# Macaron transformer block with gated convolution, gated sparse attention and RMS norms

A Trainium2 kernel in raw Bass, and a series of changes to it. Each change is traced through the code, then its result is given.

The kernel streams weight groups through four SBUF slots. The sync engine loads `raw`, the scalar engine rounds it to `w_hi`, the vector engine subtracts to get `w_lo`, and the tensor engine multiplies. The semaphores `landed`, `hi_ready`, `lo_ready` and `group_done` carry each group from one engine to the next. Two feed-forward passes enclose a mixer of causal convolution and attention; the mixer's side work hangs on weight-group numbers through `put(c, ...)`, and each engine does it after its own step for that group. PSUM banks used for transposes and small products pass between engines by `full[bank]` and `free[bank]` counts taken from `USE` or `operand_use`. In the convolution, `p_h` holds the gated input by token, the tensor engine transposes it into "cu" banks, `u_operand` copies these to `uT`, and the three taps are accumulated in `p_h` through `cv(c)`.

## The inputs

The reference program's inputs, by name, type and shape:

~~~text
x: float32 [1, 256, 2048]
ffn1_norm: float32 [1, 2048]
ffn1_wg: float32 [1, 2048, 5632]
ffn1_wu: float32 [1, 2048, 5632]
ffn1_wd: float32 [1, 5632, 2048]
mix_norm: float32 [1, 2048]
w_in: float32 [1, 2048, 5680]
conv_w: float32 [1, 3, 1024]
cmp_k_w1: float32 [1, 32, 64, 256]
cmp_k_w2: float32 [1, 256, 64]
cmp_k_pe: float32 [1, 32, 64]
cmp_v_w1: float32 [1, 32, 64, 256]
cmp_v_w2: float32 [1, 256, 64]
cmp_v_pe: float32 [1, 32, 64]
conv_out_norm: float32 [1, 1024]
attn_out_norm: float32 [1, 1024]
w_out: float32 [1, 2048, 2048]
ffn2_norm: float32 [1, 2048]
ffn2_wg: float32 [1, 2048, 5632]
ffn2_wu: float32 [1, 2048, 5632]
ffn2_wd: float32 [1, 5632, 2048]
final_norm: float32 [2048]
~~~

## The kernel

This version passes the check below. Parts that the changes do not touch are left out, as marked.

~~~python
import concourse.bass as bass
from concourse import mybir
from contextlib import ExitStack
F32 = mybir.dt.float32
F32R = mybir.dt.float32r
BF16 = mybir.dt.bfloat16
ALU = mybir.AluOpType
ACT = mybir.ActivationFunctionType
AX = mybir.AxisListType
P = 128
TOK = 256
NT = TOK // P
DM = 2048
FF = 5632
CH = 512
KD = DM // P
KF = FF // P
NFC = FF // CH
NDC = DM // CH
GK = 2
SLOTS = 4
CONV = 1024
CT = CONV // P
HEADS, KV, GRP, HD = 16, 4, 4, 64
CMP_BLOCK, CMP_STRIDE, CMP_HID = 32, 16, 256
NCMP = (TOK - CMP_BLOCK) // CMP_STRIDE + 1
NCP = 16
EPS = 1e-6
BIG = 1e30
JD = KD // GK
JF = KF // GK
JH = CT // GK
FFN_GROUPS = 2 * NFC * JD + NDC * JF
MIX0 = FFN_GROUPS
N_IN = 11
IN_COL = [3072, 3584, 4608, 5120, 4096, 2560, 512, 1536, 0, 1024, 2048]
# ... lines 37 to 47 left out
MIX_ORDER = mixer_order()
AT = {key: MIX0 + n for n, key in enumerate(MIX_ORDER)}
FFN0 = [0, MIX0 + len(MIX_ORDER)]
END = FFN0[1] + FFN_GROUPS
OUT0 = AT[("out", 0), 0]
TICK0 = AT[("in", CC_UP), 1]
def started(jb):
    return AT[("in", jb), 0]
def done(*job):
    return max(c for (jb, _), c in AT.items() if jb == job) + 1
GATE_COL = 5632
NG = 3 * HEADS
CONV_K_ORDER = [2, 3, 0, 1]
V_FFN1, V_MIX, V_FFN2, V_CONVW, V_GC, V_GA, V_PEK, V_PEV, NVEC = 0, 16, 32, 48, 72, 80, 88, 104, 120
C_ID, C_CAUSAL, C_CMASK, C_BMASK, C_VALID, C_COS, C_SIN, C_ONE = 0, 128, 256, 288, 292, 294, 422, 550
NCONST = 551
# ... lines 64 to 89 left out
def count(c, i=None, per=0):
    return c if i is None else i * per + c
def build_program(nc, a, out):
    USE, EXTRA, seen = mixer_banks()
    GU_USE = [NDC, seen[4] + NDC]
    XT_USE = {0: 0, 1: NDC + NFC, 2: seen[4]}
    XT_USE5 = {0: 0, 1: NDC + NFC, 2: seen[5]}
    GU_USE5 = [NDC, seen[5] + NDC]
    def operand_use(kind, which, b, n=0, i=None):
        base = {"x": (XT_USE, XT_USE5), "gu": (GU_USE, GU_USE5)}[kind][b][which]
        return base + n, i
# ... lines 101 to 196 left out
    assert at[0] <= qk_at
    at[0] = top
    ident = consts[:, C_ID:C_ID + P]
    cos_t = consts[:, C_COS:C_COS + NT * HD].rearrange("p (t d) -> p t d", t=NT)
    sin_t = consts[:, C_SIN:C_SIN + NT * HD].rearrange("p (t d) -> p t d", t=NT)
    ones = consts[:, C_ONE:C_ONE + 1]
    def cv(c):
        return p_h[:, c % 2, c // 2 * TOK:c // 2 * TOK + TOK]
    def cv_pair(n):
        return p_h[:, :, n * TOK:n * TOK + TOK]
    ctx = ExitStack()
    with ctx:
        ps = ctx.enter_context(nc.psum_tensor("ps", [P, 8, CH], F32))
        sem = lambda n: ctx.enter_context(nc.semaphore(n))
        landed = [sem(f"landed{s}") for s in range(SLOTS)]
        hi_ready = sem("hi_ready")
# ... lines 213 to 242 left out
        gates_scaled = sem("gates_scaled")
        gate_w_hi = sem("gate_w_hi")
        gate_w_lo = sem("gate_w_lo")
        gates_exp = sem("gates_exp")
        mins_ready = sem("mins_ready")
        u_ready = sem("u_ready")
        tap0_ready = sem("tap0_ready")
        conv_ready = sem("conv_ready")
        ysq_ready = sem("ysq_ready")
        ysum_ready = sem("ysum_ready")
        pool_step = sem("pool_step")
        ycT_hi_ready = sem("ycT_hi_ready")
        ycT_lo_ready = sem("ycT_lo_ready")
# ... lines 256 to 272 left out
        def landed_value(c, i=None, per=0):
            extra = sum(AT[("cmp",), j] <= c and AT[("cmp",), j] % SLOTS == c % SLOTS for j in range(JD))
            return count(16 * (c // SLOTS + 1 + extra), i, 16 * per // SLOTS)
        block = ctx.enter_context(nc.Block())
        @block.sync
        def _(sp):
            def load(c, src, i=None, per=0, halves=None):
# ... lines 280 to 284 left out
                else:
                    sp.dma_start(raw[:, s, :, 0:CMP_HID], halves[0]).then_inc(landed[s], 16)
                    sp.dma_start(raw[:, s, :, CMP_HID:CH], halves[1]).then_inc(landed[s], 16)
            def load_x(n):
                sp.dma_start(x[:, :, n * CH:n * CH + CH], x_in[:, :, n * CH:n * CH + CH]).then_inc(x_landed[n], 16)
            def ffn(f):
                c = FFN0[f]
                for j in range(JD):
                    if f == 0 and j % 2 == 0:
                        load_x(j // 2)
                    load(c + j, wg[f][:, GK * j:GK * j + GK, 0:CH])
                c += JD
                with sp.Fori(0, NFC - 1) as i:
                    for j in range(JD):
                        load(c + j, wu[f][:, GK * j:GK * j + GK, bass.ds(i * CH, CH)], i, 2 * JD)
                    for j in range(JD):
                        load(c + JD + j, wg[f][:, GK * j:GK * j + GK, bass.ds(i * CH + CH, CH)], i, 2 * JD)
                c += 2 * JD * (NFC - 1)
                for j in range(JD):
                    load(c + j, wu[f][:, GK * j:GK * j + GK, (NFC - 1) * CH:FF])
                c += JD
                for n in range(NDC):
                    if f == 1 and n == 1:
                        sp.wait_ge(group_done, c)
                        sp.dma_start(g_fin[:, :], a["final_norm"].partition_broadcast(P)).then_inc(g_fin_landed, 16)
                    for j in range(JF):
                        load(c + JF * n + j, wd[f][:, GK * j:GK * j + GK, n * CH:n * CH + CH])
# ... lines 312 to 331 left out
        def _(pool):
# ... lines 333 to 354 left out
            ins.then_inc(masks_ready, 1)
            pool.wait_ge(group_done, MIX0)
            pool.memset(blk_f, 0.0).then_inc(pads_zero, 1)
            ysq = lambda c: uT[:, c:c + 2, 0:TOK]
            pool.wait_ge(ysq_ready, 2)
            pool.tensor_tensor(ysq(4), ysq(4), ysq(6), ALU.add).then_inc(pool_step, 1)
            pool.wait_ge(ysq_ready, 4)
            pool.tensor_tensor(ysq(0), ysq(0), ysq(2), ALU.add).then_inc(pool_step, 1)
            pool.wait_ge(pool_step, 2)
            pool.tensor_tensor(ysq(0), ysq(0), ysq(4), ALU.add).then_inc(ysum_ready, 1)
        @block.tensor
        def _(pe):
            mm = nc.tensor.matmul
            def group(c, i, per, hi, lo, k, banks, first, last, tiles=range(NT), signal=group_done):
                pe.wait_ge(lo_ready, count(c + 1, i, per))
                s = c % SLOTS
# ... lines 371 to 380 left out
                if signal is not None:
                    ins.then_inc(signal, 1)
            def job(c, n, hi, lo, pair, i=None, per=0, after={}, before={}, ends=True):
                for j in range(n):
                    for f in before.get(j, ()):
# ... lines 386 to 389 left out
            def to_bank(bank, n, i=None, per=0):
                if n:
                    pe.wait_ge(free[bank], count(n, i, per))
            def transposes(bank, pieces):
                for o, src in pieces:
                    ins = pe.transpose(ps[:, bank, o:o + P], src, ident)
                ins.then_inc(full[bank], 1)
            def x_transposes(which, n):
                if which == 0:
                    pe.wait_ge(x_landed[n], 16)
                else:
                    pe.wait_ge(resid_done, 2 * (NDC * (1 if which == 1 else 3) - NDC + n + 1))
                for b in range(2):
                    to_bank(4 + b, operand_use("x", which, b, n)[0])
                    transposes(4 + b, [(kk * TOK + t * P, x[:, t, (4 * n + 2 * b + kk) * P:][:, 0:P])
                                       for kk in range(2) for t in range(NT)])
            def x_operand(which, n):
                for b in range(2):
                    pe.wait_ge(free[4 + b], operand_use("x", which, b, n)[0] + 1)
            def gu_transposes(f, n, i=None):
                pe.wait_ge(gu_done, count(2 * (NFC * f + n + 1), i, 2))
                for b in range(2):
                    to_bank(4 + b, operand_use("gu", f, b, n)[0], i, 1)
                    transposes(4 + b, [(kk * TOK + t * P, gu[:, t, (2 * b + kk) * P:][:, 0:P])
                                       for kk in range(2) for t in range(NT)])
            def gu_operand(f, n):
                for b in range(2):
                    pe.wait_ge(free[4 + b], operand_use("gu", f, b, n)[0] + 1)
            def vector_transposes():
                pe.wait_ge(small_landed, 16 * 10)
                pe.transpose(ps[:, 7, 0:NVEC], vec_rows[0:NVEC, :], consts[0:NVEC, 0:NVEC]).then_inc(vecs_full, 1)
            def ffn(f):
                which = 0 if f == 0 else 2
                c = FFN0[f]
                before = {2 * n: [lambda n=n: x_operand(which, n)] for n in range(NDC)}
                if f == 0:
                    x_transposes(0, 0)
                    after = {2 * n - 2: [lambda n=n: x_transposes(0, n)] for n in range(1, NDC)}
                else:
                    after = {3: [lambda: x_transposes(2, NDC - 1)]}
                job(c, JD, hT_hi, hT_lo, 0, after=after, before=before)
                c += JD
                with pe.Fori(0, NFC - 1) as i:
                    job(c, JD, hT_hi, hT_lo, 1, i, 2 * JD)
                    pe.wait_ge(silu_done, count(2 * (NFC * f + 1), i, 2))
                    job(c + JD, JD, hT_hi, hT_lo, 0, i, 2 * JD, after={3: [lambda: gu_transposes(f, 0, i)]})
                c += 2 * JD * (NFC - 1)
                job(c, JD, hT_hi, hT_lo, 1)
                c += JD
                pe.wait_ge(silu_done, 2 * NFC * (f + 1))
                for n in range(NDC):
                    if n == 0:
                        before = {0: [lambda: gu_operand(f, NFC - 2)], JF - 2: [lambda: gu_operand(f, NFC - 1)]}
                        after = {3: [lambda: gu_transposes(f, NFC - 1)]}
                        if f == 0:
                            after[6] = [vector_transposes]
                    else:
                        before = {}
                        if f == 0:
                            after = {3: [lambda: x_transposes(1, n - 1)]}
                        else:
                            after = {3: [lambda: pe.wait_ge(resid_done, 2 * (3 * NDC + n))]}
                    last = f == 1 and n == NDC - 1
                    job(c + JF * n, JF - SLOTS * last, guT_hi, guT_lo, n % 2, before=before, after=after,
                        ends=not last)
                    if last:
                        for t in range(NT):
                            for j in range(JF - SLOTS, JF):
                                ends = j == JF - 1
                                signal = group_done if t == NT - 1 else first_tile_done if ends else None
                                group(c + JF * n + j, None, 0, guT_hi, guT_lo, GK * j, [2, 3], False, ends,
                                      tiles=[t], signal=signal)
# ... lines 462 to 565 left out
            def hid_transposes():
                bank, u = USE["hidT",]
                pe.wait_ge(hid_ready, 1)
                to_bank(bank, u)
                transposes(bank, [(n * P, scr[:, n * P:n * P + P]) for n in range(2)])
# ... lines 571 to 621 left out
                def put(c, *fs):
                    after.setdefault(c, []).extend(fs)
# ... lines 624 to 680 left out
        def _(act):
            steps = [0]
            def seq(ins):
                ins.then_inc(act_step, 1)
                steps[0] += 1
                act.wait_ge(act_step, steps[0])
# ... lines 687 to 689 left out
            def vectors():
                act.wait_ge(vecs_full, 2)
                act.activation(vecs[:, KD:NVEC], ps[:, 7, KD:NVEC], ACT.Copy).then_inc(vecs_ready, 1)
                act.wait_ge(vecs_ready, 2)
            def hi(c, i=None, per=0):
                act.wait_ge(landed[c % SLOTS], landed_value(c, i, per))
                if c >= SLOTS:
                    act.wait_ge(group_done, count(c - SLOTS + 1, i, per))
                act.activation(w_hi[:, c % SLOTS, :, :], raw[:, c % SLOTS, :, :], ACT.Copy).then_inc(hi_ready, 1)
            def job(c, n, i=None, per=0, after={}):
                for j in range(n):
                    hi(c + j, i, per)
                    for f in after.get(j, ()):
                        f()
            def scaled_operand(dst, tile0, vec0, banks):
                for b, (bank, n) in enumerate(banks):
                    act.wait_ge(full[bank], n + 1)
                    for kk in range(2):
                        k = tile0 + 2 * b + kk
                        ins = act.activation(dst[:, k, :], ps[:, bank, kk * TOK:kk * TOK + TOK], ACT.Copy,
                                             scale=vecs[:, vec0 + k:vec0 + k + 1])
                    ins.then_inc(operand_hi, 1)
            def x_operand(which, n):
                vec0 = (V_FFN1, V_MIX, V_FFN2)[which]
                scaled_operand(hT_hi, 4 * n, vec0, [(4 + b, operand_use("x", which, b, n)[0]) for b in range(2)])
# ... lines 715 to 721 left out
            def x_square(phase, n, resid):
                square(phase, n, lambda: act.wait_ge(resid_done, resid))
            def root(phase):
                act.wait_ge(var_done, phase + 1)
                act.activation(var[:, phase, :], var[:, phase, :], ACT.Sqrt).then_inc(root_done, 1)
# ... lines 727 to 740 left out
            def gu_operand(f, n, i=None):
                for b in range(2):
                    act.wait_ge(full[4 + b], count(operand_use("gu", f, b, n)[0] + 1, i, 1))
                    k = 4 * n + 2 * b
                    dst = guT_hi[:, k:k + 2, :] if i is None else guT_hi[:, bass.ds(i * 4 + k, 2), :]
                    act.activation(dst, ps[:, 4 + b, :].rearrange("p (k t) -> p k t", k=2),
                                   ACT.Copy).then_inc(operand_hi, 1)
            def ffn(f):
                c = FFN0[f]
                phase = RS_FFN2 if f else RS_FFN1
                if f == 0:
                    sq = [lambda n=n: square(RS_FFN1, n, lambda: act.wait_ge(x_landed[n], 16)) for n in range(NDC)]
                    x_operand(0, 0)
                    after = {1: [sq[0]], 2: [lambda: x_operand(0, 1)], 3: [sq[1]], 4: [lambda: x_operand(0, 2)],
                             5: [sq[2]], 6: [lambda: x_operand(0, 3), sq[3]],
                             7: [lambda: root(RS_FFN1)]}
                else:
                    after = {1: [lambda: x_square(RS_FFN2, NDC - 1, 6 * NDC)],
                             4: [lambda: root(RS_FFN2)], 5: [lambda: x_operand(2, NDC - 1)]}
                job(c, JD, after=after)
                c += JD
                with act.Fori(0, NFC - 1) as i:
                    job(c, JD, i, 2 * JD, after={1: [lambda: silu_loop(f, c, i)]})
                    job(c + JD, JD, i, 2 * JD, after={5: [lambda: gu_operand(f, 0, i)]})
                c += 2 * JD * (NFC - 1)
                job(c, JD, after={1: [lambda: silu(f, NFC - 1, c)]})
                c += JD
                for n in range(NDC):
                    if n == 0:
                        after = {5: [lambda: gu_operand(f, NFC - 1)]}
                        if f == 0:
                            after[8] = [vectors]
                    elif f == 0:
                        after = {3: [lambda: x_square(RS_MIX, n - 1, 2 * n)], 5: [lambda: x_operand(1, n - 1)]}
                    else:
                        after = {3: [lambda: x_square(RS_FINAL, n - 1, 2 * (3 * NDC + n))]}
                    job(c + JF * n, JF, after=after)
            def silu_loop(f, c, i):
                act.wait_ge(group_done, count(c, i, 2 * JD))
                act.wait_ge(rs_done, (RS_FFN2 if f else RS_FFN1) + 1)
                for b in range(2):
                    base = operand_use("gu", f, b, 0)[0]
                    act.wait_ge(full[4 + b], count(base, i, 1))
                for t in range(NT):
                    act.activation(gu[:, t, :], ps[:, t, :], ACT.Silu,
                                   scale=rs[:, RS_FFN2 if f else RS_FFN1, t:t + 1]).then_inc(silu_done, 1)
            def projected(jb):
                act.wait_ge(group_done, done("in", jb))
                if jb == 0:
                    act.wait_ge(rs_done, RS_MIX + 1)
                if jb == CB_UP:
                    act.wait_ge(blk_lo_ready, 1)
                for t in range(NT):
# ... lines 794 to 797 left out
                    else:
                        buf, half = {KS: (p_kv, 0), KW: (p_kv, 1), KC: (p_kvc, 0), CC_UP: (p_cc, 0), CH_UP: (p_h, 1),
                                     CB_UP: (p_b, 1), CH_LO: (p_h, 0), CB_LO: (p_b, 0)}[jb]
                        dst = buf[:, t, half * CH:half * CH + CH]
                    act.activation(dst, src, ACT.Copy, scale=rs[:, RS_MIX, t:t + 1]).then_inc(proj_done, 1)
            def q_operand(n):
                bank, u = USE["q", n]
                act.wait_ge(full[bank], u + 1)
                act.activation(qT[:, 2 * n:2 * n + 2, :], ps[:, bank, :].rearrange("p (k t) -> p k t", k=2),
                               ACT.Copy, scale=-HD ** -0.5).then_inc(free[bank], 1)
            def kT2_operand(n):
                bank, u = USE["kvd", n]
# ... lines 810 to 813 left out
                act.activation(kT2[HD:P, v, j0:j0 + 2, 0:TOK - 1], src[HD:P, :, 1:TOK],
                               ACT.Copy).then_inc(free[bank], 1)
            def kT_operand(jp):
                bank, u = USE["kT", jp]
                act.wait_ge(full[bank], u + 1)
                act.activation(kT[:, jp, :, :], ps[:, bank, :].rearrange("p (b t) -> p b t", b=2),
                               ACT.Copy).then_inc(free[bank], 1)
            def gate_w_load():
                act.wait_ge(group_done, MIX0)
                act.dma_start(w_gate[:, :, :], w_in[:, :, GATE_COL:GATE_COL + NG]).then_inc(gate_w_landed, 16)
            def gate_weights():
                act.wait_ge(gate_w_landed, 16)
                act.activation(wg_hi[:, :, :], w_gate[:, :, :], ACT.Copy).then_inc(gate_w_hi, 1)
            def gate_rows():
                bank, u = USE["gates",]
                act.wait_ge(full[bank], u + 1)
                act.activation(gT[0:NG, :], ps[0:NG, bank, 0:TOK], ACT.Copy).then_inc(free[bank], 1)
            def blocks_hi():
                act.wait_ge(blk_ready, 1)
                act.activation(blk_hi[:, :, :], blk_f, ACT.Copy).then_inc(blk_hi_ready, 1)
            def gate_exp():
                act.wait_ge(gates_scaled, 1)
                act.activation(den[:, :, :, :], den[:, :, :, :], ACT.Exp, scale=-1.0).then_inc(gates_exp, 1)
            def exps(m):
                t = m // HEADS
# ... lines 839 to 846 left out
                                         accum_out=sums[:, m, br:br + 1])
                ins.then_inc(free[bank], 1)
            def u_operand(n):
                bank, u = USE["cu", n]
                act.wait_ge(full[bank], u + 1)
                if n == 2:
                    act.wait_ge(pads_zero, 2)
                act.activation(uT[:, 2 * n:2 * n + 2, 2:TOK + 2], ps[:, bank, :].rearrange("p (k t) -> p k t", k=2),
                               ACT.Copy).then_inc(free[bank], 1)
                act.wait_ge(free[bank], u + 1)
                for c in (2 * n, 2 * n + 1):
                    act.activation(cv(c), uT[:, c, 0:TOK], ACT.Copy,
                                   scale=vecs[:, V_CONVW + c:V_CONVW + c + 1]).then_inc(tap0_ready, 1)
            def conv_squares(n):
                act.wait_ge(conv_ready, {2: 1, 3: 2, 0: 3, 1: 4}[n])
                act.activation(uT[:, 2 * n:2 * n + 2, 0:TOK], cv_pair(n), ACT.Square).then_inc(ysq_ready, 1)
            def conv_operand(n):
                act.wait_ge(conv_ready, {2: 1, 3: 2, 0: 3, 1: 4}[n])
                for c in (2 * n, 2 * n + 1):
                    act.activation(ycT_hi[:, c, :], cv(c), ACT.Copy,
                                   scale=vecs[:, V_GC + c:V_GC + c + 1]).then_inc(ycT_hi_ready, 1)
            def gelu_copy():
                act.wait_ge(group_done, done("cmp"))
                for v in range(2):
                    ins = act.activation(scr[v * HD:v * HD + HD, 0:CMP_HID],
                                         ps[v * HD:v * HD + HD, 2, v * CMP_HID:(v + 1) * CMP_HID], ACT.Copy)
                ins.then_inc(gelu_in, 1)
            def gelu():
                act.wait_ge(gelu_in, 2)
                act.activation(scr[:, CH:CH + CMP_HID], scr[:, CH:CH + CMP_HID], ACT.Exp,
                               scale=-1.5957691216057308).then_inc(gelu_exp, 1)
            def compressed_exp():
                act.wait_ge(cdiff_ready, 2)
                act.activation(pc[:, :, :, :], pc[:, :, :, :], ACT.Exp, scale=-1.0).then_inc(cexp_ready, 1)
            def compressed_operand(t):
                bank, u = USE["pcT", t]
                act.wait_ge(full[bank], u + 1)
                act.activation(pcT[:, t, :, :], ps[:, bank, 0:TOK].rearrange("p (k t) -> p k t", k=2),
                               ACT.Copy).then_inc(free[bank], 1)
            def att_square():
                act.wait_ge(y_att_ready, 1)
                for t in range(NT):
                    seq(act.activation(junk[:, :], y_att[:, t, :], ACT.Square, accum_out=ssq[:, RS_ATT, t, 0:1]))
                act.sem_inc(ssq_done, 1)
            def att_operand(n):
                scaled_operand(aT_hi, 4 * n, V_GA, [USE["aT", n, b] for b in range(2)])
            def mixer():
                after = {}
                def put(c, *fs):
                    after.setdefault(c, []).extend(fs)
# ... lines 897 to 914 left out
                            put(TICK0 + 2 + m, lambda n=n: u_operand(n))
                        else:
                            put(TICK0 + 3 + m, lambda n=n: conv_squares(n), lambda n=n: conv_operand(n))
                put(started(CB_UP) + 1, blocks_hi)
                o = OUT0
                put(o - 1, lambda: u_operand(0), lambda: u_operand(1))
                put(o + 1, gelu_copy)
                put(o + 3, lambda: conv_operand(0), lambda: conv_operand(1))
                put(o + 4, gelu, lambda: conv_squares(0), lambda: conv_squares(1))
                put(o + 6, lambda: root(RS_CONV))
                put(o + 10, compressed_exp)
                put(o + 12, lambda: compressed_operand(0), lambda: compressed_operand(1))
                put(o + 16, lambda: att_operand(0), lambda: att_operand(1), att_square)
                put(o + 18, lambda: root(RS_ATT))
                for n in range(NDC - 1):
# ... lines 930 to 932 left out
            act.wait_ge(vecs_full, 1)
            act.activation(vecs[:, 0:KD], ps[:, 6, 0:KD], ACT.Copy).then_inc(vecs_ready, 1)
            act.wait_ge(vecs_ready, 1)
            ffn(0)
# ... lines 937 to 946 left out
            for t in range(NT):
# ... lines 948 to 954 left out
                for q in range(2):
                    cols = slice((2 + q) * CH, (3 + q) * CH)
                    act.activation(y_fin[:, t, cols], y_fin[:, t, cols], ACT.Copy,
                                   scale=rs[:, RS_FINAL, t:t + 1]).then_inc(final_act, 1)
        @block.vector
        def _(dve):
            steps = [0]
            def seq(ins):
                ins.then_inc(dve_step, 1)
                steps[0] += 1
                dve.wait_ge(dve_step, steps[0])
            tt = nc.vector.tensor_tensor
            stt = nc.vector.scalar_tensor_tensor
            def lo(c, i=None, per=0):
                dve.wait_ge(hi_ready, count(c + 1, i, per))
                s = c % SLOTS
                tt(w_lo[:, s, :, :], raw[:, s, :, :], w_hi[:, s, :, :].bitcast(F32),
                   ALU.subtract).then_inc(lo_ready, 1)
            def job(c, n, i=None, per=0, after={}):
                for j in range(n):
                    lo(c + j, i, per)
                    for f in after.get(j, ()):
                        f()
            OP_X = {0: 0, 1: 2 * (NDC + NFC), 2: 2 * (NDC + NFC + NDC + 2)}
            OP_GU = [2 * NDC, OP_X[2] + 2 * NDC]
            OP_ATT = 2 * (NDC + NFC + NDC)
            def scaled_operand(hi_t, lo_t, tile0, vec0, banks, op0):
                for b, bank in enumerate(banks):
                    dve.wait_ge(operand_hi, op0 + b + 1)
                    for kk in range(2):
                        k = tile0 + 2 * b + kk
                        ins = stt(out=lo_t[:, k, :], in0=ps[:, bank, kk * TOK:kk * TOK + TOK],
                                  scalar=vecs[:, vec0 + k:vec0 + k + 1], in1=hi_t[:, k, :].bitcast(F32),
                                  op0=ALU.mult, op1=ALU.subtract)
                    ins.then_inc(free[bank], 1)
            def x_operand(which, n):
                vec0 = (V_FFN1, V_MIX, V_FFN2)[which]
                scaled_operand(hT_hi, hT_lo, 4 * n, vec0, (4, 5), OP_X[which] + 2 * n)
            def variance(phase, width, ssq_count, cols=NDC):
                dve.wait_ge(ssq_done, ssq_count)
                if cols > 1:
                    seq(nc.vector.tensor_reduce(var[:, phase, :], ssq[:, phase, :, 0:cols], axis=AX.X, op=ALU.add))
                    src = var[:, phase, :]
                else:
                    src = ssq[:, phase, :, 0]
                nc.vector.tensor_scalar(var[:, phase, :], src, 1.0 / width, EPS, ALU.mult,
                                        ALU.add).then_inc(var_done, 1)
            def inverse_root(phase):
                dve.wait_ge(root_done, phase + 1)
                nc.vector.reciprocal(rs[:, phase, :], var[:, phase, :]).then_inc(rs_done, 1)
                dve.wait_ge(rs_done, phase + 1)
            def up(f, n, done, i=None):
                dve.wait_ge(group_done, count(done, i, 2 * JD))
                dve.wait_ge(silu_done, count(2 * (NFC * f + n + 1), i, 2))
                for t in range(NT):
                    stt(out=gu[:, t, :], in0=ps[:, 2 + t, :], scalar=rs[:, RS_FFN2 if f else RS_FFN1, t:t + 1],
                        in1=gu[:, t, :], op0=ALU.mult, op1=ALU.mult).then_inc(gu_done, 1)
            def gu_operand(f, n, i=None):
                for b in range(2):
                    dve.wait_ge(operand_hi, count(OP_GU[f] + 2 * n + b + 1, i, 2))
                    k = 4 * n + 2 * b
                    sl = slice(k, k + 2) if i is None else bass.ds(i * 4 + k, 2)
                    tt(guT_lo[:, sl, :], ps[:, 4 + b, :].rearrange("p (k t) -> p k t", k=2),
                       guT_hi[:, sl, :].bitcast(F32), ALU.subtract).then_inc(free[4 + b], 1)
            def residual(n, done, pair, scale):
                dve.wait_ge(group_done, done)
                for t in range(NT):
                    xs = x[:, t, n * CH:n * CH + CH]
                    stt(out=xs, in0=ps[:, 2 * pair + t, :], scalar=scale(t), in1=xs,
                        op0=ALU.mult, op1=ALU.add).then_inc(resid_done, 1)
            half = lambda t: 0.5
            def final_gains(n):
                dve.wait_ge(g_fin_landed, 16)
                dve.wait_ge(resid_done, 2 * (3 * NDC + n + 1))
                for t in range(NT):
                    cols = slice(n * CH, n * CH + CH)
                    tt(y_fin[:, t, cols], x[:, t, cols], g_fin[:, cols], ALU.mult).then_inc(xg_ready, 1)
            def ffn(f):
                c = FFN0[f]
                if f == 0:
                    x_operand(0, 0)
                    after = {2: [lambda: x_operand(0, 1)], 4: [lambda: x_operand(0, 2)],
                             6: [lambda: x_operand(0, 3)],
                             7: [lambda: variance(RS_FFN1, DM, NDC), lambda: inverse_root(RS_FFN1)]}
                else:
                    after = {1: [lambda: residual(NDC - 1, FFN0[1], 1, att_scale)],
                             3: [lambda: variance(RS_FFN2, DM, 3 * NDC + 1)],
                             5: [lambda: x_operand(2, NDC - 1)], 6: [lambda: inverse_root(RS_FFN2)]}
                job(c, JD, after=after)
                c += JD
                with dve.Fori(0, NFC - 1) as i:
                    job(c, JD, i, 2 * JD)
                    job(c + JD, JD, i, 2 * JD, after={1: [lambda: up(f, 0, c + JD, i)],
                                                      5: [lambda: gu_operand(f, 0, i)]})
                c += 2 * JD * (NFC - 1)
                job(c, JD)
                c += JD
                for n in range(NDC):
                    if n == 0:
                        after = {1: [lambda: up(f, NFC - 1, c)], 5: [lambda: gu_operand(f, NFC - 1)]}
                    else:
                        after = {1: [lambda: residual(n - 1, c + JF * n, (n - 1) % 2, half)]}
                        if f == 0:
                            after[5] = [lambda: x_operand(1, n - 1)]
                        else:
                            after[5] = [lambda: final_gains(n - 1)]
                    job(c + JF * n, JF, after=after)
# ... lines 1062 to 1080 left out
            def rope_kc(t):
# ... lines 1082 to 1091 left out
                vv = p_kvc[:, t, KV * HD:2 * KV * HD].rearrange("p (h d) -> p h d", d=HD)
                nc.vector.tensor_copy(dst[:, 1, :, :, :], twice(vv)).then_inc(kvd_ready, 1)
                dve.wait_ge(kvd_ready, t + 1)
            def rope_ks(br, t):
# ... lines 1096 to 1108 left out
            def blocks():
                for n in range(4):
                    bank, u = USE["kvd", n]
                    dve.wait_ge(free[bank], u + 1)
                dve.wait_ge(pads_zero, 1)
                for v in range(2):
                    toks = kT2[:, v, :, :].rearrange("p j (n s w) -> p s j n w", s=8, w=2)
                    for h in range(2):
                        pe_col = (V_PEK, V_PEV)[v] + 8 * h
                        o = blk_f[:, 8 * h:8 * h + 8, v * KV * NCP:(v + 1) * KV * NCP].rearrange(
                            "p k (j n) -> p k j n", j=KV)[:, :, :, 0:NCMP]
                        pos = vecs[:, pe_col:pe_col + 8].unsqueeze(2).unsqueeze(3).to_broadcast([P, 8, KV, NCMP])
                        ins = tt(o, toks[:, :, :, h:h + NCMP, 0], pos, ALU.add)
                ins.then_inc(blk_ready, 1)
                dve.wait_ge(blk_ready, 1)
                nc.vector.memset(uT[:, :, 0:2], 0.0).then_inc(pads_zero, 1)
            def gate_weights():
                dve.wait_ge(gate_w_hi, 1)
                tt(wg_lo[:, :, :], w_gate[:, :, :], wg_hi[:, :, :].bitcast(F32), ALU.subtract).then_inc(gate_w_lo, 1)
            def blocks_lo():
                dve.wait_ge(blk_hi_ready, 1)
                tt(blk_lo[:, :, :], blk_f, blk_hi[:, :, :].bitcast(F32), ALU.subtract).then_inc(blk_lo_ready, 1)
            def gates_in():
                bank, u = USE["gatesT",]
# ... lines 1133 to 1140 left out
            def gates_den():
                dve.wait_ge(gates_exp, 1)
                seq(nc.vector.tensor_scalar(den[:, :, :, :], den[:, :, :, :], 1.0, None, ALU.add))
# ... lines 1144 to 1150 left out
            def prob_operand(m):
                t = m // HEADS
                n = 2 * (t + 1) * P
                bank, u = USE["PT", m]
                dve.wait_ge(full[bank], u + 1)
                nc.vector.tensor_copy(probT[:, m % 2, 0:n], ps[:, bank, 0:n]).then_inc(free[bank], 1)
            def weighted(n):
                t, j = divmod(n, KV)
                m = GRP * n
                bank, u = USE["O", n]
                dve.wait_ge(full[bank], u + 1)
                seq(tt(coef[:, :, :], den[:, t, GRP * j:GRP * j + GRP, 1:3], sums[:, m:m + GRP, :], ALU.mult))
                seq(nc.vector.reciprocal(coef[:, :, :], coef[:, :, :]))
                s = scr[:, 0:CH].rearrange("p (h b d) -> p h b d", h=GRP, b=2)
                o = ps[:, bank, :].rearrange("p (h b d) -> p h b d", h=GRP, b=2)
                tt(s, o, coef[:, :, :].unsqueeze(3).to_broadcast([P, GRP, 2, HD]), ALU.mult).then_inc(free[bank], 1)
                dve.wait_ge(free[bank], u + 1)
                seq(tt(y_att[:, t, j * TOK:(j + 1) * TOK].rearrange("p (h d) -> p h d", h=GRP),
                       s[:, :, 0, :], s[:, :, 1, :], ALU.add))
            def conv_input_upper():
                dve.wait_ge(proj_done, 2 * (CH_UP + 1))
                for t in range(NT):
                    xs = p_h[:, t, CH:2 * CH]
                    tt(xs, p_cc[:, t, :], xs, ALU.mult).then_inc(u_ready, 1)
            def conv_input_lower():
                dve.wait_ge(proj_done, 2 * (CH_LO + 1))
                dve.wait_ge(group_done, done("in", CC_LO))
                for t in range(NT):
                    xs = p_h[:, t, 0:CH]
                    stt(out=xs, in0=ps[:, t, :], scalar=rs[:, RS_MIX, t:t + 1], in1=xs, op0=ALU.mult,
                        op1=ALU.mult).then_inc(u_ready, 1)
            def conv_taps(tiles):
                for n in sorted({c // 2 for c in tiles}):
                    bank, u = USE["cu", n]
                    dve.wait_ge(free[bank], u + 1)
                w = lambda tap, c: vecs[:, V_CONVW + tap * CT + c:V_CONVW + tap * CT + c + 1]
                for tap in (1, 2):
                    for c in tiles:
                        if tap == 1:
                            dve.wait_ge(tap0_ready, (c + 4) % CT + 1)
                        ins = stt(out=cv(c), in0=uT[:, c, tap:tap + TOK], scalar=w(tap, c), in1=cv(c),
                                  op0=ALU.mult, op1=ALU.add)
                    seq(ins)
            def conv_gate(n):
                bank, u = USE["cb", n]
                dve.wait_ge(full[bank], u + 1)
                tt(cv_pair(n), ps[:, bank, :].rearrange("p (k t) -> p k t", k=2), cv_pair(n), ALU.mult).then_inc(conv_ready, 1)
                dve.wait_ge(conv_ready, {2: 1, 3: 2, 0: 3, 1: 4}[n])
                dve.sem_inc(free[bank], 1)
            def conv_operand(n):
                for q, c in enumerate((2 * n, 2 * n + 1)):
                    dve.wait_ge(ycT_hi_ready, {2: 0, 3: 2, 0: 4, 1: 6}[n] + q + 1)
                    stt(out=ycT_lo[:, c, :], in0=cv(c), scalar=vecs[:, V_GC + c:V_GC + c + 1],
                        in1=ycT_hi[:, c, :].bitcast(F32), op0=ALU.mult, op1=ALU.subtract).then_inc(ycT_lo_ready, 1)
            def conv_variance():
                bank, u = USE["css",]
                dve.wait_ge(full[bank], u + 1)
                nc.vector.tensor_scalar(var[:, RS_CONV, :], ps[:, bank, 0:NT], 1.0 / CONV, EPS, ALU.mult,
                                        ALU.add).then_inc(var_done, 1)
                dve.wait_ge(var_done, RS_CONV + 1)
                dve.sem_inc(free[bank], 1)
            hx, hq = scr[:, 0:CMP_HID], scr[:, CH:CH + CMP_HID]
            def gelu_cube():
                dve.wait_ge(gelu_in, 1)
                seq(tt(hq, hx, hx, ALU.mult))
                seq(nc.vector.tensor_scalar(hq, hq, 0.044715, 1.0, ALU.mult, ALU.add))
                tt(hq, hq, hx, ALU.mult).then_inc(gelu_in, 1)
            def gelu_out():
                dve.wait_ge(gelu_exp, 1)
                seq(nc.vector.tensor_scalar(hq, hq, 1.0, None, ALU.add))
                seq(nc.vector.reciprocal(hq, hq))
                tt(hx, hx, hq, ALU.mult).then_inc(hid_ready, 1)
            def hidden_operand():
                bank, u = USE["hidT",]
# ... lines 1225 to 1265 left out
            def compressed_weighted(n):
# ... lines 1267 to 1271 left out
                c = csum[:, t, :].rearrange("p (jp two r) -> p two jp r", two=2, r=GRP)[:, par, :, :]
                tt(s, o, c.unsqueeze(3).to_broadcast([P, 2, GRP, HD]), ALU.mult).then_inc(free[bank], 1)
                dve.wait_ge(free[bank], u + 1)
                y = y_att[:, t, :].rearrange("p (jp two m) -> p two jp m", two=2, m=GRP * HD)[:, par, :, :]
# ... lines 1276 to 1280 left out
            def att_operand(n):
                scaled_operand(aT_hi, aT_lo, 4 * n, V_GA, (4, 5), OP_ATT + 2 * n)
            conv_scale = lambda t: rs[:, RS_CONV, t:t + 1]
            att_scale = lambda t: rs[:, RS_ATT, t:t + 1]
            def mixer():
                after = {}
                def put(c, *fs):
                    after.setdefault(c, []).extend(fs)
# ... lines 1289 to 1314 left out
                put(started(CB_UP) + 2, blocks_lo)
                put(started(CB_UP) + 4, conv_input_upper)
                put(TICK0 + 3 + max(m for m in EXTRA if EXTRA[m][0] == "cu"), lambda: conv_taps([4, 5, 6, 7]))
                o = OUT0
                put(o - 4, conv_input_lower)
                put(o, lambda: conv_taps([0, 1]))
                put(o + 1, lambda: conv_taps([2, 3]))
                put(o + 2, lambda: conv_gate(0), lambda: conv_gate(1))
                put(o + 3, lambda: conv_operand(0), lambda: conv_operand(1), gelu_cube)
                put(o + 4, gelu_out)
                put(o + 6, conv_variance, lambda: inverse_root(RS_CONV))
                put(o + 7, lambda: residual(0, done("out", 0), 0, conv_scale), hidden_operand)
                put(o + 8, compressed_operands)
# ... lines 1328 to 1350 left out
            for t in range(NT):
                if t == 0:
                    dve.wait_ge(first_tile_done, 1)
                else:
                    dve.wait_ge(group_done, END)
                xs = x[:, t, DM - CH:DM]
                stt(out=xs, in0=ps[:, 2 + t, :], scalar=0.5, in1=xs, op0=ALU.mult,
                    op1=ALU.add).then_inc(resid_done, 1)
                dve.wait_ge(resid_done, 8 * NDC - NT + t + 1)
                tt(y_fin[:, t, DM - CH:DM], xs, g_fin[:, DM - CH:DM], ALU.mult).then_inc(xg_ready, 1)
                dve.wait_ge(final_ssq[t], 1)
                v = var[:, RS_FINAL, t:t + 1]
                seq(nc.vector.tensor_reduce(v, ssq[:, RS_FINAL, t, :], axis=AX.X, op=ALU.add))
                nc.vector.tensor_scalar(v, v, 1.0 / DM, EPS, ALU.mult, ALU.add).then_inc(final_var[t], 1)
                dve.wait_ge(final_root[t], 1)
                nc.vector.reciprocal(rs[:, RS_FINAL, t:t + 1], v).then_inc(final_rs[t], 1)
                dve.wait_ge(final_rs[t], 1)
                for q in range(2):
                    cols = slice(q * CH, (q + 1) * CH)
                    nc.vector.tensor_scalar(y_fin[:, t, cols], y_fin[:, t, cols], rs[:, RS_FINAL, t:t + 1], None,
                                            ALU.mult).then_inc(final_dve, 1)
def shape_constants():
    import numpy as np
# ... lines 1374 to 1392 left out
_INS = ['x', 'ffn1_norm', 'ffn1_wg', 'ffn1_wu', 'ffn1_wd', 'mix_norm', 'w_in', 'conv_w', 'cmp_k_w1', 'cmp_k_w2',
        'cmp_k_pe', 'cmp_v_w1', 'cmp_v_w2', 'cmp_v_pe', 'conv_out_norm', 'attn_out_norm', 'w_out', 'ffn2_norm',
        'ffn2_wg', 'ffn2_wu', 'ffn2_wd', 'final_norm']
def kernel(**inputs):
# ... lines 1397 to 1402 left out
    for name in _INS + ["shape_consts"]:
        v = shape_constants() if name == "shape_consts" else _np.ascontiguousarray(inputs[name])
        arrays[f"in_{name}_dram"] = v
        args[name] = nc.dram_tensor(f"in_{name}_dram", v.shape, _mybir.dt.from_np(v.dtype), kind="ExternalInput").ap()
    out = nc.dram_tensor("out_0_dram", (1, TOK, DM), _mybir.dt.from_np(_np.dtype("float32")),
# ... lines 1408 to 1412 left out
~~~

## The check

Each version is built for the chip and then run in the instruction-level simulator with its race detector on. The run must end, and the outputs must be finite and agree with the reference within bounds. A version can fail by a data race (a PSUM bank conflict among them), a semaphore race, a deadlock, NaN or inf, wrong values, a read of memory that it has not written, or a refusal by the build. The simulator fills memory that was never written with NaN and refuses most reads of bytes that still belong to an earlier tile.

## Change 1, to the kernel above

~~~diff
--- before.py
+++ after.py
@@ -200,10 +200,9 @@
     cos_t = consts[:, C_COS:C_COS + NT * HD].rearrange("p (t d) -> p t d", t=NT)
     sin_t = consts[:, C_SIN:C_SIN + NT * HD].rearrange("p (t d) -> p t d", t=NT)
     ones = consts[:, C_ONE:C_ONE + 1]
-    def cv(c):
-        return p_h[:, c % 2, c // 2 * TOK:c // 2 * TOK + TOK]
-    def cv_pair(n):
-        return p_h[:, :, n * TOK:n * TOK + TOK]
+    def cv(c, n=1):
+        lo = (c // 4) * CH + (c % 2) * TOK
+        return p_h[:, (c % 4) // 2, lo:lo + n * TOK]
     ctx = ExitStack()
     with ctx:
         ps = ctx.enter_context(nc.psum_tensor("ps", [P, 8, CH], F32))
@@ -859,7 +858,8 @@
                                    scale=vecs[:, V_CONVW + c:V_CONVW + c + 1]).then_inc(tap0_ready, 1)
             def conv_squares(n):
                 act.wait_ge(conv_ready, {2: 1, 3: 2, 0: 3, 1: 4}[n])
-                act.activation(uT[:, 2 * n:2 * n + 2, 0:TOK], cv_pair(n), ACT.Square).then_inc(ysq_ready, 1)
+                act.activation(uT[:, 2 * n:2 * n + 2, 0:TOK], cv(2 * n, 2).rearrange("p (k t) -> p k t", k=2),
+                               ACT.Square).then_inc(ysq_ready, 1)
             def conv_operand(n):
                 act.wait_ge(conv_ready, {2: 1, 3: 2, 0: 3, 1: 4}[n])
                 for c in (2 * n, 2 * n + 1):
@@ -1194,7 +1194,7 @@
             def conv_gate(n):
                 bank, u = USE["cb", n]
                 dve.wait_ge(full[bank], u + 1)
-                tt(cv_pair(n), ps[:, bank, :].rearrange("p (k t) -> p k t", k=2), cv_pair(n), ALU.mult).then_inc(conv_ready, 1)
+                tt(cv(2 * n, 2), ps[:, bank, :], cv(2 * n, 2), ALU.mult).then_inc(conv_ready, 1)
                 dve.wait_ge(conv_ready, {2: 1, 3: 2, 0: 3, 1: 4}[n])
                 dve.sem_inc(free[bank], 1)
             def conv_operand(n):
~~~

The change lays the convolution tiles out so that cv(2 * n) and cv(2 * n + 1) are contiguous in one row of p_h, and drops cv_pair. Two things are to be checked: whether every p_h range that u_operand's tap 0 writes through cv(c) has already been read by all "cu" transposes, and whether conv_squares and conv_gate pair each tile with its matching half of uT and the bank.

`u_operand(n)` copies a "cu" bank into `uT[:, 2 * n:2 * n + 2, 2:TOK + 2]`. That bank therefore holds channel tiles 2n and 2n + 1, which stand in columns 256n to 256n + 255 of both rows of `p_h`. The new `cv(4)` is row 0, columns 512 to 767, and `cv(5)` is row 0, columns 768 to 1023. Those last columns belong to channel tiles 6 and 7, the input of the n = 3 transposes.

`u_operand(2)` comes first, as the `tap0_ready` counts `(c + 4) % CT + 1` show. Its waits are `full[bank]` for ("cu", 2), `pads_zero`, and its own `free[bank]`; none names the bank of ("cu", 3). Its tap 0 write to `cv(5)` is thus unordered against the n = 3 transposes' reads of row 0 from column 768. If the write lands first, they read tap products where the gated input stood.

The pairing is right: `cv(2 * n, 2)` spans 512 adjacent columns, `cv(2 * n)` then `cv(2 * n + 1)`, matching the bank and both `uT` tiles. The race on `p_h` remains.

Verdict: it fails with a data race.

Result: the version failed with a data race.

~~~text
RaceCondition: Single-core race (core 0)
READ(p_h_76) without proper synchronization with prior op WRITE(p_h_76) which is Activation instruction #507, but this READ is only synchronized with Activation instructions through #505.
Prior Instruction I-7725 : ACT Activation out=[dt.float32@p_h_76_set+768:[[2048, 128], [1, 256]]] in=[dt.float32@uT_78_set+1290:[[2064, 128], [1, 256]], 0, dt.float32@vecs_51_set+53:[[120, 128], [1, 1]], 0] func=ActivationFunctionType.Copy  update:S[tap0_ready]++1
Current Instruction I-4061 :  PE Matmult wait:S[bank_free7]>=16 out=[dt.float32@ps_set+3584:[[4096, 128], [1, 128]]] in=[dt.float32@consts_49_set:[[551, 128], [1, 128]], dt.float32@p_h_76_set+768:[[2048, 128], [1, 128]]] start_tensor_calc=True stop_tensor_calc=True is_transpose=True tile_size=(128, 128) tile_position=(0, 0) 
~~~

## Change 2, to the kernel above

~~~diff
--- before.py
+++ after.py
@@ -200,10 +200,9 @@
     cos_t = consts[:, C_COS:C_COS + NT * HD].rearrange("p (t d) -> p t d", t=NT)
     sin_t = consts[:, C_SIN:C_SIN + NT * HD].rearrange("p (t d) -> p t d", t=NT)
     ones = consts[:, C_ONE:C_ONE + 1]
-    def cv(c):
-        return p_h[:, c % 2, c // 2 * TOK:c // 2 * TOK + TOK]
-    def cv_pair(n):
-        return p_h[:, :, n * TOK:n * TOK + TOK]
+    def cv(c, n=1):
+        lo = (c // 4) * CH + (c % 2) * TOK
+        return p_h[:, (c % 4) // 2, lo:lo + n * TOK]
     ctx = ExitStack()
     with ctx:
         ps = ctx.enter_context(nc.psum_tensor("ps", [P, 8, CH], F32))
@@ -246,7 +245,6 @@
         gates_exp = sem("gates_exp")
         mins_ready = sem("mins_ready")
         u_ready = sem("u_ready")
-        tap0_ready = sem("tap0_ready")
         conv_ready = sem("conv_ready")
         ysq_ready = sem("ysq_ready")
         ysum_ready = sem("ysum_ready")
@@ -850,27 +848,18 @@
                 bank, u = USE["cu", n]
                 act.wait_ge(full[bank], u + 1)
                 if n == 2:
-                    act.wait_ge(pads_zero, 2)
+                    act.wait_ge(blk_ready, 1)
                 act.activation(uT[:, 2 * n:2 * n + 2, 2:TOK + 2], ps[:, bank, :].rearrange("p (k t) -> p k t", k=2),
                                ACT.Copy).then_inc(free[bank], 1)
-                act.wait_ge(free[bank], u + 1)
-                for c in (2 * n, 2 * n + 1):
-                    act.activation(cv(c), uT[:, c, 0:TOK], ACT.Copy,
-                                   scale=vecs[:, V_CONVW + c:V_CONVW + c + 1]).then_inc(tap0_ready, 1)
             def conv_squares(n):
                 act.wait_ge(conv_ready, {2: 1, 3: 2, 0: 3, 1: 4}[n])
-                act.activation(uT[:, 2 * n:2 * n + 2, 0:TOK], cv_pair(n), ACT.Square).then_inc(ysq_ready, 1)
+                act.activation(uT[:, 2 * n:2 * n + 2, 0:TOK], cv(2 * n, 2).rearrange("p (k t) -> p k t", k=2),
+                               ACT.Square).then_inc(ysq_ready, 1)
             def conv_operand(n):
                 act.wait_ge(conv_ready, {2: 1, 3: 2, 0: 3, 1: 4}[n])
                 for c in (2 * n, 2 * n + 1):
                     act.activation(ycT_hi[:, c, :], cv(c), ACT.Copy,
                                    scale=vecs[:, V_GC + c:V_GC + c + 1]).then_inc(ycT_hi_ready, 1)
-            def gelu_copy():
-                act.wait_ge(group_done, done("cmp"))
-                for v in range(2):
-                    ins = act.activation(scr[v * HD:v * HD + HD, 0:CMP_HID],
-                                         ps[v * HD:v * HD + HD, 2, v * CMP_HID:(v + 1) * CMP_HID], ACT.Copy)
-                ins.then_inc(gelu_in, 1)
             def gelu():
                 act.wait_ge(gelu_in, 2)
                 act.activation(scr[:, CH:CH + CMP_HID], scr[:, CH:CH + CMP_HID], ACT.Exp,
@@ -918,9 +907,8 @@
                 put(started(CB_UP) + 1, blocks_hi)
                 o = OUT0
                 put(o - 1, lambda: u_operand(0), lambda: u_operand(1))
-                put(o + 1, gelu_copy)
-                put(o + 3, lambda: conv_operand(0), lambda: conv_operand(1))
-                put(o + 4, gelu, lambda: conv_squares(0), lambda: conv_squares(1))
+                put(o + 3, lambda: conv_operand(0), lambda: conv_operand(1), gelu)
+                put(o + 4, lambda: conv_squares(0), lambda: conv_squares(1))
                 put(o + 6, lambda: root(RS_CONV))
                 put(o + 10, compressed_exp)
                 put(o + 12, lambda: compressed_operand(0), lambda: compressed_operand(1))
@@ -1120,8 +1108,6 @@
                         pos = vecs[:, pe_col:pe_col + 8].unsqueeze(2).unsqueeze(3).to_broadcast([P, 8, KV, NCMP])
                         ins = tt(o, toks[:, :, :, h:h + NCMP, 0], pos, ALU.add)
                 ins.then_inc(blk_ready, 1)
-                dve.wait_ge(blk_ready, 1)
-                nc.vector.memset(uT[:, :, 0:2], 0.0).then_inc(pads_zero, 1)
             def gate_weights():
                 dve.wait_ge(gate_w_hi, 1)
                 tt(wg_lo[:, :, :], w_gate[:, :, :], wg_hi[:, :, :].bitcast(F32), ALU.subtract).then_inc(gate_w_lo, 1)
@@ -1184,17 +1170,20 @@
                     bank, u = USE["cu", n]
                     dve.wait_ge(free[bank], u + 1)
                 w = lambda tap, c: vecs[:, V_CONVW + tap * CT + c:V_CONVW + tap * CT + c + 1]
-                for tap in (1, 2):
+                if tiles[0] == 4:
+                    seq(nc.vector.memset(uT[:, :, 0:2], 0.0))
+                for tap in range(3):
                     for c in tiles:
-                        if tap == 1:
-                            dve.wait_ge(tap0_ready, (c + 4) % CT + 1)
-                        ins = stt(out=cv(c), in0=uT[:, c, tap:tap + TOK], scalar=w(tap, c), in1=cv(c),
-                                  op0=ALU.mult, op1=ALU.add)
+                        if tap == 0:
+                            ins = nc.vector.tensor_scalar(cv(c), uT[:, c, 0:TOK], w(0, c), None, ALU.mult)
+                        else:
+                            ins = stt(out=cv(c), in0=uT[:, c, tap:tap + TOK], scalar=w(tap, c), in1=cv(c),
+                                      op0=ALU.mult, op1=ALU.add)
                     seq(ins)
             def conv_gate(n):
                 bank, u = USE["cb", n]
                 dve.wait_ge(full[bank], u + 1)
-                tt(cv_pair(n), ps[:, bank, :].rearrange("p (k t) -> p k t", k=2), cv_pair(n), ALU.mult).then_inc(conv_ready, 1)
+                tt(cv(2 * n, 2), ps[:, bank, :], cv(2 * n, 2), ALU.mult).then_inc(conv_ready, 1)
                 dve.wait_ge(conv_ready, {2: 1, 3: 2, 0: 3, 1: 4}[n])
                 dve.sem_inc(free[bank], 1)
             def conv_operand(n):
@@ -1210,6 +1199,12 @@
                 dve.wait_ge(var_done, RS_CONV + 1)
                 dve.sem_inc(free[bank], 1)
             hx, hq = scr[:, 0:CMP_HID], scr[:, CH:CH + CMP_HID]
+            def gelu_copy():
+                dve.wait_ge(group_done, done("cmp"))
+                for v in range(2):
+                    ins = nc.vector.tensor_copy(hx[v * HD:v * HD + HD, :],
+                                                ps[v * HD:v * HD + HD, 2, v * CMP_HID:(v + 1) * CMP_HID])
+                ins.then_inc(gelu_in, 1)
             def gelu_cube():
                 dve.wait_ge(gelu_in, 1)
                 seq(tt(hq, hx, hx, ALU.mult))
@@ -1318,7 +1313,7 @@
                 o = OUT0
                 put(o - 4, conv_input_lower)
                 put(o, lambda: conv_taps([0, 1]))
-                put(o + 1, lambda: conv_taps([2, 3]))
+                put(o + 1, gelu_copy, lambda: conv_taps([2, 3]))
                 put(o + 2, lambda: conv_gate(0), lambda: conv_gate(1))
                 put(o + 3, lambda: conv_operand(0), lambda: conv_operand(1), gelu_cube)
                 put(o + 4, gelu_out)
~~~

The change makes each cv pair contiguous, moves the first convolution tap and gelu_copy from the scalar to the vector engine, and moves the uT pad memset, on the vector engine already, from blocks to conv_taps. Two things are to be checked: whether all "cu" transposes reading a p_h range finish before conv_taps writes cv(c) there, and whether uT[:, :, 0:2] is zeroed after the last use of those bytes and before tap 0 reads them.

Tile c of `uT` comes from `p_h` columns 128c to 128c + 127 of both rows. `conv_taps([4, 5, 6, 7])` waits on `free[bank]` for n = 2 and n = 3, which `u_operand` raises only after `full[bank]`, so columns 512 to 1023 have been read before `cv(4)` to `cv(7)` fill them. `conv_taps([0, 1])` waits for n = 0 alone, yet `cv(1)` is row 0, columns 256 to 511, read by the n = 1 transposes. `u_operand(1)` stands at `o - 1` on the scalar engine, ahead of `hi(o)`, and `lo(o)` waits for `hi_ready` at o + 1 ahead of the hook at `o`. The `full[bank]` wait for n = 1 has therefore passed too.

`u_operand(2)` now waits on `blk_ready` itself and writes columns 2 to 257, beside the pads. The memset follows the `free[bank]` waits, hence `blk_ready` and the last instruction of `blocks`. `seq` waits for its completion before the same engine reads tap 0. `conv_squares` overwrites pads only after `conv_ready`. `gelu_copy` still gives `gelu_in` its first increment and `gelu_cube` its second. `gelu`, now at `o + 3`, follows the scalar `conv_operand` calls that `gelu_cube` stands behind, so the two engines do not wait in a circle.

Verdict: it passes the check.

Result: the version passed the check.

## Change 3, to the kernel above

~~~diff
--- before.py
+++ after.py
@@ -1210,6 +1210,12 @@
                 dve.wait_ge(var_done, RS_CONV + 1)
                 dve.sem_inc(free[bank], 1)
             hx, hq = scr[:, 0:CMP_HID], scr[:, CH:CH + CMP_HID]
+            def gelu_copy():
+                dve.wait_ge(group_done, done("cmp"))
+                for v in range(2):
+                    ins = nc.vector.tensor_copy(hx[v * HD:v * HD + HD, :],
+                                                ps[v * HD:v * HD + HD, 2, v * CMP_HID:(v + 1) * CMP_HID])
+                ins.then_inc(gelu_in, 1)
             def gelu_cube():
                 dve.wait_ge(gelu_in, 1)
                 seq(tt(hq, hx, hx, ALU.mult))
@@ -1318,7 +1324,7 @@
                 o = OUT0
                 put(o - 4, conv_input_lower)
                 put(o, lambda: conv_taps([0, 1]))
-                put(o + 1, lambda: conv_taps([2, 3]))
+                put(o + 1, gelu_copy, lambda: conv_taps([2, 3]))
                 put(o + 2, lambda: conv_gate(0), lambda: conv_gate(1))
                 put(o + 3, lambda: conv_operand(0), lambda: conv_operand(1), gelu_cube)
                 put(o + 4, gelu_out)
~~~

The change defines gelu_copy on the vector engine and schedules it at o + 1, with the scalar engine's gelu_copy kept. Two things are to be checked: whether gelu_in reaching 2 implies that gelu_cube has written its result before gelu reads it, and whether all writes to scr[:, 0:CMP_HID] are ordered against each other and before gelu_cube's reads.

`gelu_in` now receives three increments: one from each engine's `gelu_copy` and one from the last instruction of `gelu_cube`. The scalar engine's `gelu` waits for 2, which the two copies alone supply, so it no longer implies that `hq` is written. Both copies also write `scr[:, 0:CMP_HID]` with no order between them, and the count of 1 at which `gelu_cube` starts is met by either copy alone. The early release of `gelu` is a fault, but it stands at `o + 4`.

The copies themselves stand at `o + 1` on both engines, and each begins by reading `ps[v * HD:v * HD + HD, 2, ...]`, PSUM bank 2. Each waits only for `group_done` of `done("cmp")`. The vector engine's `lo(o + 1)` waits for `hi_ready` at o + 2, which covers the scalar engine through `hi(o + 1)`; the scalar copy follows that. Nothing orders the two reads.

The Trainium skill, page "PSUM — Partial Sum Buffer", counts two engines on one bank and quadrant as a collision, reads against reads included. The copies for v = 0 both use partitions 0 to 63, so they conflict there first.

Verdict: it fails with a data race.

Result: the version failed with a data race.

~~~text
PsumBankConflict: PSUM bank conflict (core 0): DVE READ(ps) and the earlier Activation READ(ps) both use PSUM bank 2, partitions 0-31, and nothing orders them: the earlier instruction is Activation instruction #582 and engine DVE is only synchronized with Activation instructions through #581. Two engines may not access one 2048-byte PSUM bank within the same 32-partition quadrant at the same time, reads included and whether or not their bytes overlap (here partitions 0-63 on Activation and 0-63 on DVE): the bank is one single-ported RAM per partition and the hardware does not arbitrate. On trn2 the NEFF runs to completion and NRT reports TRAINIUM_NC_ERROR_TYPE_PSUM_COLLISION (NRT_EXEC_COMPLETED_WITH_ERR, code 1004), a colliding read can return corrupted data and a colliding Activation or DVE write is mostly dropped; measured for every pairing of a PE write, an Activation read or write and a DVE read or write in one block, clean across quadrants and across banks. Order the two with a semaphore wait, or put them on different banks. (neuron-cc's scheduler fences such pairs, in a pass concourse does not run; Tile serializes the accesses to each PSUM bank.)
[cut]
~~~
